# A change to a kernel

A Trainium2 kernel in raw Bass. Each change is traced through the code before it is run; then its result is given, and at the end why.

## The inputs

From the reference program:

~~~python
D_MODEL = 1024
BATCH = 1
SEQ = 256
DEPTH = 1
HEAD_DIM = 64
SB_HEADS = (D_MODEL // 2) // HEAD_DIM
DIFF_HEADS = (D_MODEL // 2) // (2 * HEAD_DIM)
SB_WIDTH = SB_HEADS * HEAD_DIM
DIFF_WIDTH = DIFF_HEADS * 2 * HEAD_DIM
MIX_WIDTH = SB_WIDTH + DIFF_WIDTH
IN_WIDTH = 3 * MIX_WIDTH
D_FF = -(-8 * D_MODEL // (3 * 256)) * 256
Q_BLOCK = 128
ROPE_THETA = 10000.0
NORM_EPS = 1e-6
SUBLN_EPS = 1e-5
DEPTH_2 = 2
N_Q_HEADS = 8
N_KV_HEADS = 2
Q_PER_KV = N_Q_HEADS // N_KV_HEADS
WINDOW = 128
ATTN_BLOCK = 128
ATTN_Q_WIDTH = N_Q_HEADS * HEAD_DIM
ATTN_KV_WIDTH = N_KV_HEADS * HEAD_DIM
N_RET_HEADS = 8
RET_KEY_DIM = 32
RET_VAL_DIM = 64
RET_CHUNK = 128
RET_QK_WIDTH = N_RET_HEADS * RET_KEY_DIM
RET_V_WIDTH = N_RET_HEADS * RET_VAL_DIM
D_FF_DENSE = 2816
N_EXPERTS = 8
TOP_K = 2
D_FF_EXPERT = 1408
N_DENSE_LAYERS = (DEPTH_2 + 1) // 2
N_MOE_LAYERS = DEPTH_2 // 2
IN_WIDTH_2 = sum(IN_SIZES)
DEEPNORM_ALPHA = (2 * DEPTH_2) ** 0.25
DEEPNORM_BETA = (8 * DEPTH_2) ** -0.25
def setup_inputs(seed=0):
    out = dict(first_inputs(seed))
    for name, value in second_inputs(seed + 1).items():
        if name != "x":
            out[name + "_2"] = value
    return out
def setup_inputs(seed=0):
    import zlib
    import numpy as np
    out = dict(_drawn_inputs(seed))
    spreads = {}
    factors = {'diff_q_norm_g': 4.317,
     'diff_k_norm_g': 5.42,
     'lambda_q1': 55.884,
     'lambda_k2': 2.822,
     'diff_subln_g': 4.792,
     'ffn_norm_g': 4.291,
     'ln_emb_g_2': 2.692,
     'ln_emb_b_2': 2.697,
     'b_gate_2': 52.355,
     'sink_logits_2': 61.75,
     'decay_fwd_2': 21.896,
     'decay_bwd_2': 22.016,
     'w_o_attn_2': 2.729,
     'router_b_2': 52.558}
    for name, (base, spread) in spreads.items():
        noise = np.random.default_rng([zlib.crc32(name.encode()), seed]).standard_normal(out[name].shape)
        drawn = base * np.exp(spread * noise) if base else spread * noise
        out[name] = jnp.asarray(drawn.astype(out[name].dtype))
    for name, factor in factors.items():
        out[name] = (out[name] * factor).astype(out[name].dtype)
    return out
~~~

## The kernel

This version passes the check below. Parts that the changes do not touch are left out, as marked.

~~~python
import math
from contextlib import ExitStack
import numpy as np
import concourse.bass as bass
from concourse import mybir
F32 = mybir.dt.float32
F32R = mybir.dt.float32r
U32 = mybir.dt.uint32
ALU = mybir.AluOpType
ACT = mybir.ActivationFunctionType
AX = mybir.AxisListType
P = 128
T = 256
TT = T // P
D = 1024
KT = D // P
# ... lines 17 to 26 left out
LOOP = PAIRS_DENSE - TAIL
# ... lines 28 to 45 left out
RAW_MOE = 2 * RING
# ... lines 47 to 104 left out
    at = 0
# ... lines 106 to 110 left out
def two_blocks(nc, A, const_dram, out):
    with ExitStack() as ctx:
        def sb(name, shape, dt=F32):
            return ctx.enter_context(nc.sbuf_tensor(name, shape, dt))
        def sem(name):
            return ctx.enter_context(nc.semaphore(name))
# ... lines 117 to 124 stand in the diff
        h_lo_t = sb("h_lo_t", [P, 2, T], F32R)
        zeros = sb("zeros", [P, 512], F32R)
        x = sb("x", [P, TT, D])
        gb = sb("gb", [P, 2, D])
        const = sb("const", list(CONST_TABLE.shape))
        small = sb("small", [P, 768])
        scr_at = nc.sbuf_base + (-nc.sbuf_base) % 32
        scr = sb("scr", [P, 16896])
        ps = ctx.enter_context(nc.psum_tensor("ps", [P, 8, 512], F32))
# ... lines 134 to 154 left out
        normed = area(14848, TT, D)
        d_a, d_e = [s_a, area(3072, 4, 384)], [s_b, area(14848, 4, 384)]
        silu_t, hid = area(4096, 2, T), area(4608, 2, T)
        def over(name, parent_at, at, n, dt=F32R):
# ... lines 159 to 161 left out
        flat = lambda v: v[:, :, :].rearrange("p k t -> p (k t)")
        wd_hi = [None, flat(mt_hi), over("wd_hi2", scr_at, 6144, UNIT)[:, :], over("wd_hi3", scr_at, 10240, UNIT)[:, :]]
        wd_lo = [None, flat(mt_lo), over("wd_lo2", scr_at, 8192, UNIT)[:, :], over("wd_lo3", scr_at, 12288, UNIT)[:, :]]
        wo_hi, wo_lo = over("wo_hi", scr_at, 5888, UNIT)[:, :], over("wo_lo", scr_at, 7936, UNIT)[:, :]
        raw_moe = [raw[:, (U_MOE + k) % RING, :] for k in range(RING)] + [area(at, UNIT) for at in (0, 2048, 4096)]
        wh_moe = [w_hi[:, (U_MOE + k) % RING, :] for k in range(RING)] + [flat(mt_hi)]
        wl_moe = [w_lo[:, (U_MOE + k) % RING, :] for k in range(RING)] + [flat(mt_lo)]
        xg_hi = [over("xg_hi0", scr_at, 6144, 1024), over("xg_hi1", scr_at, 7168, 1024)]
        xg_lo = [over("xg_lo0", scr_at, 8192, 1024), over("xg_lo1", scr_at, 9216, 1024)]
        h_hi_m = over("h_hi_m", scr_at, 10240, FT * P)
        h_lo_m = over("h_lo_m", scr_at, 10240 + FT * P, FT * P)
        y_hi = over("y_hi", scr_at, 10240 + 2 * FT * P, 1024)
        y_lo = over("y_lo", scr_at, 11264 + 2 * FT * P, 1024)
# ... lines 175 to 181 stand in the diff
        spill_told = area(16384, TT, SPILLS, 2)
        spill_of = area(16400, TT, 3, SPILLS, EXPERTS)
        spill_qty = area(16544, TT, 3, SPILLS)
        spill_in = area(16576, TT, 3, EXPERTS)
        spill_on = area(16640, SPILLS, EXPERTS)
        spill_tmp = area(16664, 3, EXPERTS)
# ... lines 188 to 200 left out
        y_mix = area(9984, 2, TT, D)
        merged = area(0, TT, D)
# ... lines 203 to 226 left out
        slot_of = sb("slot_of", [P, 2 * PASSES])[:, :].rearrange("p (e c) -> p e c", c=2)
        spill = sb("spill", [P, 2 * SPILLS], mybir.dt.int32)
        idx_u = sb("idx_u", [P, TT, 8], U32)
        slot_token = sb("slot_token", [P, PASSES], U32)
        x_dram = nc.dram_tensor("x_dram", (T, D), F32, kind="Internal").ap()
        rw_hi = sb("rw_hi", [P, KT * 8], F32R)
        rw_lo = sb("rw_lo", [P, KT * 8], F32R)
        rw_raw = sb("rw_raw", [P, KT * 8])
        rb = tiny(184, 8)
        logit_t = sb("logit_t", [EXPERTS, T])
        spare = tiny(764, 1)
        raw_landed = [sem(f"raw_landed{i}") for i in range(RING)]
        raw_moe_landed = [raw_landed[(U_MOE + k) % RING] for k in range(RING)] + [sem(f"raw_moe_landed{i}") for i in range(RING)]
        hi_ready, lo_ready, unit_used = sem("hi_ready"), sem("lo_ready"), sem("unit_used")
# ... lines 241 to 246 stand in the diff
        x_turned, xg_hi_ready, xg_ready = sem("x_turned"), sem("xg_hi_ready"), sem("xg_ready")
        y_hi_ready, y_ready, pick_ready = sem("y_hi_ready"), sem("y_ready"), sem("pick_ready")
        act_step, dve_step, pool_step = sem("act_step"), sem("dve_step"), sem("pool_step")
        x_landed = [sem(f"x_landed{t}") for t in range(TT)]
        consts_landed, small1_landed = sem("consts_landed"), sem("small1_landed")
        gb_landed, gb_used = sem("gb_landed"), sem("gb_used")
        var_ready, rstd_ready = sem("var_ready"), sem("rstd_ready")
        rows_ready, rows_turned, xt_hi_ready, xt_ready = sem("rows_ready"), sem("rows_turned"), sem("xt_hi_ready"), sem("xt_ready")
        zeroed = sem("zeroed")
        stored = sem("stored")
        S = {}
        def ev(name):
            if name not in S:
                S[name] = sem(name)
            return S[name]
        block = ctx.enter_context(nc.Block())
        class Chain:
            def __init__(self, engine, step):
                self.engine, self.step, self.n = engine, step, 0
            def __call__(self, ins):
                self.n += 1
                ins.then_inc(self.step, 1)
                self.engine.wait_ge(self.step, self.n)
        def wait_evacuated(eng, q):
# ... lines 271 to 276 stand in the diff
        def _(sp):
            sp.dma_start(x[:, 0, :], A["x"][0, 0:P, :]).then_inc(x_landed[0], 16)
            sp.dma_start(ident, const_dram[:, 0:P]).then_inc(ev("ident_landed"), 16)
            sp.dma_start(x[:, 1, :], A["x"][0, P:T, :]).then_inc(x_landed[1], 16)
            first = k_major(A["w_in"][0])[:, :, IN1[0][1]:IN1[0][1] + 256]
            whole = raw[:, 0, :].rearrange("p (k n) -> p k n", k=KT)
# ... lines 283 to 289 left out
            def fill(place, landed, first, second, width):
                for half, src in ((0, first), (1, second)):
                    dst = place[:, half * width:(half + 1) * width]
                    if len(src.shape) == 3:
                        dst = dst.rearrange("p (k n) -> p k n", k=src.shape[1])
                    elif len(src.shape) == 4:
                        dst = dst.rearrange("p (e k n) -> p e k n", e=src.shape[1], k=src.shape[2])
                    sp.dma_start(dst, src).then_inc(landed, 16)
# ... lines 298 to 329 left out
            def load_moe(m, e):
# ... lines 331 to 345 left out
                dst = raw_moe[m % RAW_MOE][:, 0:rows * width].rearrange("p (k n) -> p k n", n=width)
                sp.dma_start(dst[:, 0:2], v[:, 0:2]).then_inc(raw_moe_landed[m % RAW_MOE], 16)
                sp.dma_start(dst[:, 2:], v[:, 2:]).then_inc(raw_moe_landed[m % RAW_MOE], 16)
# ... lines 349 to 372 left out
        def _(pool):
# ... lines 374 to 379 left out
            def load_norm(n):
                if n:
                    pool.wait_ge(gb_used, n)
                for i, v in enumerate(norms[n]):
                    if v is not None:
                        pool.dma_start(gb[:, i, :], row(v, D)).then_inc(gb_landed, 16)
# ... lines 386 to 389 left out
            pool.wait_ge(unit_used, 2)
# ... lines 391 to 470 left out
        def _(act):
            link = Chain(act, act_step)
            A_ = nc.scalar.activation
            def split_hi(u, slot, count):
                act.wait_ge(raw_landed[slot], count * 32)
                if not (isinstance(u, int) and u < RING):
                    act.wait_ge(unit_used, u - RING + 1)
                A_(w_hi[:, slot, :], raw[:, slot, :], ACT.Copy).then_inc(hi_ready, 1)
            def split_to(u, dst, used):
                act.wait_ge(raw_landed[u % RING], (u // RING + 1) * 32)
                act.wait_ge(unit_used, used)
                A_(dst, raw[:, u % RING, :], ACT.Copy).then_inc(hi_ready, 1)
# ... lines 483 to 485 left out
            def evac(u, q, dst, src, func=ACT.Copy):
                act.wait_ge(unit_used, u + 1)
                A_(dst, src, func).then_inc(evacuated[q % 2], 1)
            def fetch_table(func):
                A_(spare, table("ones")[:, 0:1], func)
            def take_turned(n, t, half):
                act.wait_ge(rows_turned, 4 * n + 2 * t + half + 1)
                A_(xt_hi[:, 4 * half:4 * half + 4, t * P:(t + 1) * P],
                   ps[:, 2 + 2 * t + half, :].rearrange("p (k s) -> p k s", k=4), ACT.Copy).then_inc(xt_hi_ready, 1)
# ... lines 495 to 505 left out
            def first_norm():
# ... lines 507 to 511 left out
                A_(w_hi[:, 0, 0:1024], raw[:, 0, 0:1024], ACT.Copy).then_inc(ev("first_hi"), 1)
# ... lines 513 to 517 left out
                A_(w_hi[:, 0, 1024:2048], raw[:, 0, 1024:2048], ACT.Copy).then_inc(hi_ready, 1)
                take_turned(0, 1, 0)
                take_turned(0, 1, 1)
            def root(n, src, dst):
                act.wait_ge(ev("group_var"), n + 1)
                A_(dst, src, ACT.Sqrt).then_inc(ev("group_root"), 1)
# ... lines 524 to 526 left out
            def unit1(n):
# ... lines 528 to 531 left out
                dst = {"q": qT[:, 2 * second:2 * second + 2, :], "k": kT[:, 2 * second:2 * second + 2, :],
# ... lines 533 to 548 left out
            def sb_pv(g):
                act.wait_ge(ev("sb_pv"), g + 1)
                A_(mt_hi[:, 2 * g:2 * g + 2, :], ps[:, 6 + g, :].rearrange("p (k t) -> p k t", k=2), ACT.Copy).then_inc(ev("sb_mt_hi"), 1)
# ... lines 552 to 558 left out
            def d_t(_):
                for i in range(2):
                    act.wait_ge(ev("d_turned"), i + 1)
                    A_(dqkT[i], ps[:, 2 + 2 * i:4 + 2 * i, :].rearrange("p b (k t) -> p (b k) t", k=2), ACT.Copy).then_inc(ev("d_copied"), 1)
# ... lines 563 to 570 left out
            def d_x(g):
                act.wait_ge(ev("d_probs_turned"), g + 1)
                A_(s_c[:, 2:4, :], ps[:, 6:8, 0:384], ACT.Copy).then_inc(ev("d_probsT"), 1)
            def d_norm(_):
                for b in range(2):
                    act.wait_ge(ev("d_out_turned"), b + 1)
                    A_(mt_hi[:, 4 + 2 * b:6 + 2 * b, :], ps[:, 2 + b, :].rearrange("p (k t) -> p k t", k=2), ACT.Copy).then_inc(ev("d_mt_hi"), 1)
            def wo(n):
                act.wait_ge(unit_used, U_WO + n + 1)
# ... lines 580 to 582 left out
                act.wait_ge(ev("lam_sums"), 1)
                A_(lam2, lam2, ACT.Exp).then_inc(ev("lam_exp"), 1)
            tasks = {"unit": unit1, "sb_z": sb_z, "sb_cum": sb_cum, "sb_pv": sb_pv, "rot": rot, "d_t": d_t, "d_s": d_s,
                     "d_p": lambda g: None, "d_x": d_x, "d_pv": lambda g: None, "d_rows": lambda _: root(2, ss[:, 0:8], rs[:, 0:8]),
                     "d_norm": d_norm, "wo_half": lambda n: None, "wo": wo}
            for name, n in ORDER1:
                if (name, n) == ("rot", 0):
                    mixing_weights()
# ... lines 591 to 598 stand in the diff
                split_hi(u + 2 + RING, (s0[0] + 2) % RING, count[2])
            def counts(u0, extra):
                return [(u0 + j + RING) // RING + 1 + extra for j in range(3)]
            def ffn(u0, q0, h0):
                with act.Fori(0, LOOP) as i:
                    ffn_pair(u0 + i * 3, (u0, q0), h0 + i * 2, [i + c for c in counts(u0, 0)])
# ... lines 605 to 612 stand in the diff
                    if i + 1 < TAIL:
                        split_to(ut + 3 * i + 5, wd_hi[i + 1], ut)
                fetch_table(ACT.Sqrt)
                split_to(ut + 3 * TAIL + 2, w_hi[:, (u0 + 2) % RING, :], ut + 2 * TAIL + 1)
            norm(1)
            ffn(U_FFN1, Q_FFN1, H_FFN1)
            norm(2, fetch=False)
            def mixer(l):
                U, Q = U_MIX[l], Q_MIX[l]
                def evac_wide(n, tiles=range(TT)):
                    done = [evacuated[(Q + n - 1 + t) % 2] for t in range(TT)]
                    for t in tiles:
                        if t:
                            act.wait_ge(unit_used, U + n + 1)
# ... lines 627 to 629 left out
                        if n == 8:
                            A_(vr[:, t, :], src, ACT.Copy).then_inc(done[t], 1)
                        else:
                            A_(sg[:, n // 10, t, :], src, ACT.Silu).then_inc(done[t], 1)
                def unit(n):
                    src = ps[:, (Q + n) % 2, :]
                    two = src.rearrange("p (t c) -> p t c", t=2)
                    if n == 0:
                        evac_wide(1, [0])
                        act.wait_ge(unit_used, U + 1)
# ... lines 640 to 643 left out
                    else:
                        act.wait_ge(unit_used, U + n + 1)
                    done = evacuated[(Q + n) % 2]
                    if n in (2, 3):
                        A_(qaT[:, 2 * n - 4:2 * n - 2, :], two, ACT.Copy).then_inc(done, 1)
                    elif n == 4:
# ... lines 650 to 652 left out
                        A_(va, src[:, T:2 * T].rearrange("p (t c) -> p t c", t=2), ACT.Copy).then_inc(done, 1)
                    elif n == 5:
                        A_(qrT, two, ACT.Copy).then_inc(done, 1)
                    elif n == 6:
                        A_(krT, two, ACT.Copy, scale=32 ** -0.5).then_inc(done, 1)
# ... lines 658 to 683 left out
                def gqa_t(g):
                    act.wait_ge(ev("g_turned"), 2 * l + g + 1)
                    A_(g_t, ps[:, 2:6, :].rearrange("p h (k t) -> p h k t", k=2), ACT.Copy).then_inc(ev("g_probsT"), 1)
                def gqa_out(_):
                    for b in range(2):
                        act.wait_ge(ev("attn_turned"), 2 * l + b + 1)
                        A_(mt_hi[:, 2 * b:2 * b + 2, :], ps[:, 2 + b, :].rearrange("p (k t) -> p k t", k=2), ACT.Copy).then_inc(ev("attn_hi"), 1)
# ... lines 691 to 693 left out
                def ret_t(b):
                    act.wait_ge(ev("ret_turned"), 2 * l + b + 1)
                    A_(mt_hi[:, 4 + 2 * b:6 + 2 * b, :], ps[:, 2 + b, :].rearrange("p (k t) -> p k t", k=2), ACT.Copy).then_inc(ev("ret_hi"), 1)
                def merge(c):
                    for b in (2 * c, 2 * c + 1):
                        act.wait_ge(ev("merged_turned"), 4 * l + b + 1)
                        A_(xt_hi[:, 2 * b:2 * b + 2, :], ps[:, 2 + b, :].rearrange("p (k t) -> p k t", k=2), ACT.Copy).then_inc(ev("merged_hi"), 1)
# ... lines 701 to 728 left out
            A_(rw_hi[:, :], rw_raw[:, :], ACT.Copy).then_inc(ev("router_hi"), 1)
# ... lines 730 to 732 left out
            A_(logit_t[:, :], ps[0:EXPERTS, 2, 0:T], ACT.Copy).then_inc(ev("logit_t"), 1)
            act.wait_ge(ev("top_diff"), 1)
            A_(tw[:, :, 0:1], tw[:, :, 0:1], ACT.Exp).then_inc(ev("top_exp"), 1)
            def split_moe(m):
# ... lines 737 to 741 left out
                act.wait_ge(unit_used, U_MOE + m - W_MOE + 1 if m >= W_MOE else U_MIX[1] + 23)
                A_(wh_moe[s][:, 0:width], raw_moe[k][:, 0:width], ACT.Copy).then_inc(hi_ready, 1)
            def take_rows(e, half, bank):
                act.wait_ge(x_turned, 2 * e + half + 1)
                A_(xg_hi[e % 2][:, half * 512:half * 512 + 512], ps[:, bank, :], ACT.Copy).then_inc(xg_hi_ready, 1)
            def expert(e):
                m, u = PER_EXPERT * e, U_MOE + PER_EXPERT * e
                more = e + 1 < PASSES
                def silu(c):
                    act.wait_ge(unit_used, u + 4 * c + 2)
                    n = CHUNKS[c][1]
                    A_(silu_m[:, 0:n], ps[:, 0, 0:n], ACT.Silu).then_inc(silued, 1)
                def take_hidden(c):
                    act.wait_ge(hid_turned, 3 * e + c + 1)
                    first, n = DOWN_TILES[c]
                    A_(h_hi_m[:, first * P:(first + n) * P], ps[:, 0 if c == 2 else 2, 0:n * P], ACT.Copy).then_inc(hid_hi_m, 1)
                def take_y(c):
                    act.wait_ge(unit_used, u + 17 + c)
                    A_(y_hi[:, c * 512:c * 512 + 512], ps[:, 3 - 2 * c, :], ACT.Copy).then_inc(y_hi_ready, 1)
# ... lines 761 to 813 left out
        def _(dve):
            link = Chain(dve, dve_step)
            TTo, TS, STT, CP = nc.vector.tensor_tensor, nc.vector.tensor_scalar, nc.vector.scalar_tensor_tensor, nc.vector.tensor_copy
            def split_lo(u, slot):
                dve.wait_ge(hi_ready, u + 1)
                TTo(w_lo[:, slot, :], raw[:, slot, :], w_hi[:, slot, :].bitcast(F32), ALU.subtract).then_inc(lo_ready, 1)
# ... lines 820 to 825 left out
            def low_of(dst_lo, dst_hi, bank, wait_for, count, done):
                dve.wait_ge(wait_for, count)
                TTo(dst_lo, ps[:, bank, :].rearrange("p (k t) -> p k t", k=2), dst_hi.bitcast(F32), ALU.subtract).then_inc(done, 1)
            def part_stats(t, c):
                return nc.vector.bn_stats(stats[:, t, c, :], x[:, t, c * 512:(c + 1) * 512])
            def norm(n, rms=False, turned=True, ready=None, begun=0, early=(), after=()):
# ... lines 832 to 836 left out
                def head(t):
                    link(nc.vector.bn_aggr(mv[:, t, :], stats[:, t, :, :]))
                    if rms:
                        link(TTo(ms[:, t:t + 1], mv[:, t, 0:1], mv[:, t, 0:1], ALU.mult))
                        TS(ms[:, t:t + 1], ms[:, t:t + 1], mv[:, t, 1:2], RMS_EPS, ALU.add, ALU.add).then_inc(var_ready, 1)
                    else:
                        TS(ms[:, t:t + 1], mv[:, t, 1:2], LN_EPS, None, ALU.add).then_inc(var_ready, 1)
                def tail(t):
                    dve.wait_ge(rstd_ready, 2 * n + t + 1)
                    link(nc.vector.reciprocal(rstd[:, t:t + 1], rstd[:, t:t + 1]))
                    for c in (slice(0, 512), slice(512, D)):
                        if rms:
                            STT(normed[:, t, c], x[:, t, c], rstd[:, t:t + 1], gb[:, 0, c], ALU.mult, ALU.mult).then_inc(rows_ready, 1)
                        else:
                            link(STT(x[:, t, c], x[:, t, c], mv[:, t, 0:1], gb[:, 0, c], ALU.subtract, ALU.mult))
                            STT(x[:, t, c], x[:, t, c], rstd[:, t:t + 1], gb[:, 1, c], ALU.mult, ALU.add).then_inc(rows_ready, 1)
                def low(t, half):
                    if turned:
                        dve.wait_ge(xt_hi_ready, 4 * n + 2 * t + half + 1)
                        k, s = slice(4 * half, 4 * half + 4), slice(t * P, (t + 1) * P)
                        TTo(xt_lo[:, k, s], ps[:, 2 + 2 * t + half, :].rearrange("p (k s) -> p k s", k=4),
                            xt_hi[:, k, s].bitcast(F32), ALU.subtract).then_inc(xt_ready, 1)
# ... lines 859 to 882 left out
            def group_rstd(n, eps, width, groups):
                TS(ss[:, 0:groups], ss[:, 0:groups], 1.0 / width, eps, ALU.mult, ALU.add).then_inc(ev("group_var"), 1)
# ... lines 885 to 888 left out
            def take_low(t, half):
                dve.wait_ge(xt_hi_ready, 2 * t + half + 1)
                k, s = slice(4 * half, 4 * half + 4), slice(t * P, (t + 1) * P)
                TTo(xt_lo[:, k, s], ps[:, 2 + 2 * t + half, :].rearrange("p (k s) -> p k s", k=4),
                    xt_hi[:, k, s].bitcast(F32), ALU.subtract).then_inc(xt_ready, 1)
            def first_norm():
# ... lines 895 to 899 left out
                TS(ms[:, 0:1], ms[:, 0:1], mv[:, 0, 1:2], RMS_EPS, ALU.add, ALU.add).then_inc(var_ready, 1)
                dve.wait_ge(gb_landed, 16)
                dve.wait_ge(x_landed[1], 16)
                for t in range(TT):
                    if t:
                        dve.wait_ge(ev("second_squared"), 1)
                        TS(ms[:, 1:2], ss[:, 0:1], 1.0 / D, RMS_EPS, ALU.mult, ALU.add).then_inc(var_ready, 1)
# ... lines 907 to 912 left out
                TTo(w_lo[:, 0, 0:1024], raw[:, 0, 0:1024], w_hi[:, 0, 0:1024].bitcast(F32), ALU.subtract).then_inc(ev("first_lo"), 1)
# ... lines 914 to 919 left out
                TTo(w_lo[:, 0, 1024:2048], raw[:, 0, 1024:2048], w_hi[:, 0, 1024:2048].bitcast(F32), ALU.subtract).then_inc(lo_ready, 1)
# ... lines 921 to 925 left out
            def mixing_weights():
                dve.wait_ge(small1_landed, 16 * 7)
                link(TTo(lam4[:, 0:3:2, :], lam4[:, 0:3:2, :], lam4[:, 1:4:2, :], ALU.mult))
                nc.vector.tensor_reduce(lam2, lam4[:, 0:3:2, :], AX.X, ALU.add).then_inc(ev("lam_sums"), 1)
# ... lines 930 to 953 left out
            def sb_cum(g):
                dve.wait_ge(ev("sb_acc"), g + 1)
                TTo(s_a, ps[:, 2:6, 0:384], s_a, ALU.add).then_inc(ev("sb_sum"), 1)
# ... lines 957 to 960 left out
            def rot(i):
# ... lines 962 to 970 left out
                TTo(v, v, rt, ALU.add).then_inc(ev("rotated"), 1)
# ... lines 972 to 1003 left out
            def d_rows(_):
# ... lines 1005 to 1007 left out
                link(nc.vector.tensor_reduce(ss[:, 0:8].rearrange("p (t h) -> p t h", t=TT), sq, AX.X, ALU.add))
# ... lines 1009 to 1017 left out
            def add_unit(u, q, n, alpha):
                dve.wait_ge(unit_used, u + 1)
                v = x[:, :, n * 256:(n + 1) * 256]
                STT(v, v, alpha, ps[:, q % 2, :].rearrange("p (t c) -> p t c", t=2), ALU.mult, ALU.add).then_inc(evacuated[q % 2], 1)
# ... lines 1022 to 1030 left out
                     "wo_half": lambda n: None,
                     "wo": lambda n: add_unit(U_WO + n, 12 + n, n, 1.0)}
            for name, n in ORDER1:
                if (name, n) == ("sb_z", 0):
                    dve.wait_ge(consts_landed, 16)
                if (name, n) == ("rot", 0):
# ... lines 1037 to 1048 stand in the diff
                split_lo(u + 2 + RING, (s0[0] + 2) % RING)
            def add_acc(n, alpha):
                def part(t, c):
                    if (t, c) == (1, 1):
                        dve.wait_ge(unit_used, U_MIX[n])
                    else:
                        dve.wait_ge(acc_done, 3 * n + 2 * t + c + 1)
                    v = x[:, t, c * 512:(c + 1) * 512]
                    link(STT(v, v, alpha, ps[:, 2 + 2 * t + c, :], ALU.mult, ALU.add))
                return part
            def ffn(u0, q0, h0):
                with dve.Fori(0, LOOP) as i:
                    ffn_pair(u0 + i * 3, (u0, q0), h0 + i * 2)
                ut, ht = u0 + 3 * LOOP, h0 + 2 * LOOP
# ... lines 1063 to 1070 stand in the diff
                    if i + 1 < TAIL:
                        split_lo_to(ut + 3 * i + 5, wd_hi[i + 1], wd_lo[i + 1])
            norm(1, rms=True, begun=1, after=[U_FFN1 + 2])
            ffn(U_FFN1, Q_FFN1, H_FFN1)
            norm(2, ready=add_acc(0, 1.0), after=[U_MIX[0] + 2])
            def mixer(l):
                U, Q = U_MIX[l], Q_MIX[l]
                def unit(n):
                    if n in (12, 14, 16, 18):
                        c = (n - 12) // 2
                        dve.wait_ge(ev("b_row"), 16 * (4 * l + c + 1))
                        for t in range(TT):
                            if t:
                                dve.wait_ge(unit_used, U + n + 1)
                            else:
                                dve.wait_ge(ev("first_rows"), 7 * l + PAIRS.index(n - 1) + 1)
                            bank = (Q + n - 1 + t) % 2
                            TTo(gates[:, t, c * 512:(c + 1) * 512], ps[:, bank, :], b_row, ALU.add).then_inc(evacuated[bank], 1)
                    split_next(U + n)
                def log_decay(_):
                    dve.wait_ge(ev("lg_exp"), l + 1)
                    TS(lg_t[:, 2, :], lg_t[:, 1, :], 1.0, None, ALU.add).then_inc(ev("lg_one"), 1)
                    dve.wait_ge(ev("lg_ln"), l + 1)
                    link(TS(ss[:, 0:16], lg_t[:, 2, :], -1.0, -1.0, ALU.add, ALU.mult))
                    link(TTo(ss[:, 0:16], lg_t[:, 1, :], ss[:, 0:16], ALU.add))
                    link(nc.vector.reciprocal(rs[:, 0:16], lg_t[:, 2, :]))
                    link(TTo(ss[:, 0:16], ss[:, 0:16], rs[:, 0:16], ALU.mult))
                    link(TTo(lg, lg, ss[:, 0:16], ALU.add))
# ... lines 1099 to 1153 left out
                def ret_var(b):
                    dve.wait_ge(ev("ret_squared"), 2 * l + b + 1)
                    link(nc.vector.tensor_reduce(ss[:, 0:16].rearrange("p (w h) -> p w h", h=4), y_sq[b], AX.X, ALU.add))
                    TS(ss[:, 0:16], ss[:, 0:16], 1.0 / 64, LN_EPS, ALU.mult, ALU.add).then_inc(ev("group_var"), 1)
                def ret_norm(b):
# ... lines 1159 to 1164 left out
                    TTo(sg[:, 0, :, c], sg[:, 0, :, c], sg[:, 1, :, c], ALU.add).then_inc(ev("ret_rows"), 1)
# ... lines 1166 to 1169 left out
                def ya_out(n):
                    q, c = Q + 19 + n, slice(n * 512, n * 512 + 512)
                    dve.wait_ge(unit_used, U + 19 + n + 1)
                    dve.wait_ge(ev("gate_ready"), 2 * l + 1)
                    TTo(y_mix[:, 0, :, c], product_banks(n), gates[:, :, c], ALU.mult).then_inc(evacuated[q % 2], 1)
                def yr(n):
                    q, c = Q + 21 + n, slice(n * 512, n * 512 + 512)
                    dve.wait_ge(unit_used, U + 21 + n + 1)
                    dve.wait_ge(ev("gate_ready"), 2 * l + 2)
                    TTo(y_mix[:, 1, :, c], product_banks(n), gates[:, :, D + n * 512:D + n * 512 + 512], ALU.mult).then_inc(evacuated[q % 2], 1)
                    wait_evacuated(dve, q - 2)
                    wait_evacuated(dve, q)
                    TTo(merged[:, :, c], y_mix[:, 0, :, c], y_mix[:, 1, :, c], ALU.add).then_inc(ev("merged_rows"), 1)
# ... lines 1183 to 1185 left out
                def add_out(t, c):
                    q = Q + 23 + 2 * t + c
                    if t:
                        dve.wait_ge(unit_used, U + 26 + c)
# ... lines 1190 to 1192 left out
                    STT(v, v, ALPHA, ps[:, q % 2, :], ALU.mult, ALU.add).then_inc(evacuated[q % 2], 1)
# ... lines 1194 to 1212 left out
            dve.wait_ge(xt_ready, 4 * 6)
# ... lines 1214 to 1236 left out
            TTo(sel8[:, 0, :, :], sel8[:, 0, :, :], sel8[:, 1, :, :], ALU.add).then_inc(ev("selected"), 1)
# ... lines 1238 to 1258 left out
            def take_rows(e, half, bank):
                dve.wait_ge(xg_hi_ready, 2 * e + half + 1)
                v = slice(half * 512, half * 512 + 512)
                TTo(xg_lo[e % 2][:, v], ps[:, bank, :], xg_hi[e % 2][:, v].bitcast(F32), ALU.subtract).then_inc(xg_ready, 1)
# ... lines 1263 to 1266 left out
            def expert(e):
                m, u = PER_EXPERT * e, U_MOE + PER_EXPERT * e
                more = e + 1 < PASSES
                def gate_up(c):
                    dve.wait_ge(unit_used, u + 4 * c + 4)
# ... lines 1272 to 1352 left out
        def _(pe):
            MM, TR = nc.tensor.matmul, nc.tensor.transpose
            def product(dst, a_hi, a_lo, b_hi, b_lo, start, stop):
                MM(dst, a_hi, b_hi, start=start, stop=False)
                MM(dst, a_hi, b_lo, start=False, stop=False)
                return MM(dst, a_lo, b_hi, start=False, stop=stop)
            def weights_still(s, col, dst, xh=xt_hi, xl=xt_lo, step=256, fresh=None):
                for k in range(KT):
                    if fresh is not None and k % 4 == 0:
                        pe.wait_ge(xt_ready, 4 * fresh + 3 + k // 4 if fresh else 2 + k // 2)
                    if fresh == 0 and k == 4:
                        pe.wait_ge(lo_ready, 1)
# ... lines 1365 to 1370 stand in the diff
                    tok = slice(t * P, (t + 1) * P)
                    last = product(dst, xh[:, k0 + k, tok], xl[:, k0 + k, tok], w_hi[:, s, w], w_lo[:, s, w], start and k == 0, stop and k == nk - 1)
                return last
            def begin(u, q):
                pe.wait_ge(lo_ready, u + 1)
                if q >= 2:
# ... lines 1377 to 1395 left out
            def unit1(n):
# ... lines 1397 to 1401 left out
                for c in range(2):
                    dst = ps[:, n % 2, c * 256:(c + 1) * 256]
                    last = weights_still(s, c * P, dst, fresh=0 if n == 0 else None) if IN1[n][0] in "qk" else tokens_still(s, c, dst)
                last.then_inc(unit_used, 1)
# ... lines 1406 to 1479 left out
            def wo_half(n):
# ... lines 1481 to 1484 left out
                MM(ps[:, (12 + n) % 2, :], zeros[:, 0:P], zeros[:, :], start=True, stop=False)
                for t in range(TT):
                    for k in range(KT // 2):
                        w = slice(k * 256, k * 256 + 256)
                        tok, s = slice(t * P, (t + 1) * P), (U_WO + n) % RING
                        product(ps[:, (12 + n) % 2, t * 256:(t + 1) * 256], mt_hi[:, k, tok], mt_lo[:, k, tok],
                                w_hi[:, s, w], w_lo[:, s, w], False, False)
            def wo(n):
# ... lines 1493 to 1496 left out
                for t in range(TT):
                    for k in range(KT // 2 if n < 2 else 0, KT):
                        w = slice(k * 256, k * 256 + 256)
                        tok, s = slice(t * P, (t + 1) * P), u % RING
                        last = product(ps[:, (12 + n) % 2, t * 256:(t + 1) * 256], mt_hi[:, k, tok], mt_lo[:, k, tok],
                                       w_hi[:, s, w], w_lo[:, s, w], n >= 2 and k == 0, n >= 2 and k == KT - 1)
                if n < 2:
                    last = MM(ps[:, (12 + n) % 2, :], zeros[:, 0:P], zeros[:, :], start=False, stop=True)
                last.then_inc(unit_used, 1)
            tasks = {"unit": unit1, "sb_z": sb_z, "sb_cum": sb_cum, "sb_pv": sb_pv, "rot": lambda n: None, "d_t": d_t,
                     "d_s": d_s, "d_p": lambda n: None, "d_x": d_x, "d_pv": d_pv, "d_rows": lambda n: None, "d_norm": d_norm,
                     "wo_half": wo_half, "wo": wo}
            for name, n in ORDER1:
                tasks[name](n)
            def ffn_pair(u, s0, half_q, fresh=None):
                for j in range(2):
# ... lines 1513 to 1523 stand in the diff
                    tok = slice(t * P, (t + 1) * P)
                    for c in range(2):
                        w = slice(j * 1024 + c * 512, j * 1024 + (c + 1) * 512)
                        last = product(ps[:, 2 + 2 * t + c, :], h_hi_t[:, j, tok], h_lo_t[:, j, tok], w_hi[:, s, w], w_lo[:, s, w],
                                       fresh is not None and j == 0, False)
                    return last
                for j in range(2):
                    pe.wait_ge(evacuated[(s0[1] + j) % 2], half_q[j] + 1)
                    for t in range(TT):
                        last = down(j, t)
                last.then_inc(unit_used, 1)
            def ffn(u0, q0, fresh):
                ffn_pair(u0, (u0, q0), [(q0 + j) // 2 for j in range(2)], fresh)
                with pe.Fori(1, LOOP) as i:
                    ffn_pair(u0 + i * 3, (u0, q0), [i + (q0 + j) // 2 for j in range(2)])
                ut, norm = u0 + 3 * LOOP, fresh + 1
                def gate_up(i, j):
# ... lines 1541 to 1548 stand in the diff
                    pe.wait_ge(lo_ready, ut + 3 * i + 3)
                    tok = slice(t * P, (t + 1) * P)
                    for j in range(2):
                        pe.wait_ge(evacuated[(q0 + j) % 2], LOOP + i + 1 + (q0 + j) // 2)
                        w = slice(j * 1024 + c * 512, j * 1024 + (c + 1) * 512)
                        last = product(ps[:, 2 + 2 * t + c, :], h_tail_hi[i][:, j, tok], h_tail_lo[i][:, j, tok], hi[:, w], lo[:, w],
                                       False, i == TAIL - 1 and j == 1)
# ... lines 1556 to 1565 left out
                last.then_inc(unit_used, 1)
# ... lines 1567 to 1575 left out
                last.then_inc(unit_used, TAIL - 1)
# ... lines 1577 to 1579 left out
            def mixer(l):
                U, Q = U_MIX[l], Q_MIX[l]
# ... lines 1582 to 1588 left out
                def wide_unit(n, part):
# ... lines 1590 to 1593 left out
                    last.then_inc(unit_used, 1)
                def by_rows(n, fresh=None):
                    for t in range(TT):
                        if t and fresh is not None:
                            turn_rows(fresh, x, [1])
                        for part in range(2):
                            if fresh is not None:
                                pe.wait_ge(xt_ready, 4 * fresh + 2 * t + part + 1)
# ... lines 1602 to 1604 left out
                            if t:
                                last.then_inc(unit_used, 1)
                def unit(n):
# ... lines 1608 to 1624 left out
                    last.then_inc(unit_used, 1)
# ... lines 1626 to 1692 left out
                def half_product(n):
# ... lines 1694 to 1705 left out
                    last.then_inc(unit_used, 1)
# ... lines 1707 to 1715 left out
                def out(_):
# ... lines 1717 to 1734 left out
                    part(1, 1, True).then_inc(unit_used, 1)
                    part(2, 1, True).then_inc(unit_used, 1)
                    turn_half(3 + 2 * l, x, 0, 0)
                    part(0, 1, False).then_inc(unit_used, 1)
                    turn_half(3 + 2 * l, x, 0, 1)
                    part(3, 1, False).then_inc(unit_used, 1)
# ... lines 1741 to 1753 left out
            pe.wait_ge(xt_ready, 4 * 6)
# ... lines 1755 to 1769 left out
            MM(ps[:, 3, 16:24], ones, second, start=False, stop=True).then_inc(ev("ranked"), 1)
# ... lines 1771 to 1786 left out
            def scatter(e, c, stop=False):
                pe.wait_ge(y_ready, 2 * e + c + 1)
                pe.wait_ge(pick_ready, e + 1)
                for t in range(TT):
                    tok, v, dst = slice(t * P, (t + 1) * P), slice(c * 512, c * 512 + 512), ps[:, 4 + 2 * t + c, :]
# ... lines 1792 to 1794 left out
            def expert(e):
# ... lines 1796 to 1798 left out
                def rows(p):
                    kind, c, half = EXPERT_UNITS[p]
                    n, s = CHUNKS[c][1], (e * PER_EXPERT + p) % W_MOE
                    bank = 0 if kind == "G" else 1
# ... lines 1803 to 1818 left out
                    last.then_inc(unit_used, 1)
                def turn_hidden(c):
                    pe.wait_ge(hid_rows, 3 * e + c + 1)
                    first, n = DOWN_TILES[c]
                    bank = 0 if c == 2 else 2
# ... lines 1824 to 1830 left out
                def down(p):
# ... lines 1832 to 1843 left out
                    last.then_inc(unit_used, 1)
# ... lines 1845 to 1927 left out
~~~

## The check

Each version is built for the chip and then run in the instruction-level simulator with its race detector on. The run must end, and the outputs must be finite and agree with the reference within bounds. A version can fail by a data race, a semaphore race, a deadlock, NaN or inf, wrong values, a read of memory that it has not written, or a refusal by the build. The simulator fills memory that was never written with NaN and refuses most reads of bytes that still belong to an earlier tile.

## Change 1, to the kernel above

~~~diff
--- before.py
+++ after.py
@@ -117,8 +117,8 @@
         raw = sb("raw", [P, RING, UNIT])
         w_hi = sb("w_hi", [P, RING, UNIT], F32R)
         w_lo = sb("w_lo", [P, RING, UNIT], F32R)
-        xt_hi = sb("xt_hi", [P, KT, T], F32R)
-        xt_lo = sb("xt_lo", [P, KT, T], F32R)
+        xt = sb("xt", [P, KT, 2, T], F32R)
+        xt_hi, xt_lo = xt[:, :, 0, :], xt[:, :, 1, :]
         mt_hi = sb("mt_hi", [P, KT, T], F32R)
         mt_lo = sb("mt_lo", [P, KT, T], F32R)
         h_hi_t = sb("h_hi_t", [P, 2, T], F32R)
@@ -175,7 +175,7 @@
         silu_m = area(15872, 512)
         hid_m = const[:, 512:1024]
         pick_now = [h_hi_t[:, 0, :], h_lo_t[:, 0, :]]
-        x_rows = [flat(xt_hi)[:, 0:D].bitcast(F32), flat(xt_hi)[:, D:2 * D].bitcast(F32), flat(xt_lo)[:, 0:D].bitcast(F32)]
+        x_rows = [xt[:, 2 * i:2 * i + 2, :, :].rearrange("p k a t -> p (k a t)").bitcast(F32) for i in range(3)]
         pick = area(10240, TT, EXPERTS, P)
         told = area(12288, TT, EXPERTS, 2)
         spill_pick = area(15104, TT, SPILLS, P)
@@ -241,6 +241,7 @@
         evacuated = [sem("evacuated0"), sem("evacuated1")]
         silu_ready, hid_ready, hid_hi = sem("silu_ready"), sem("hid_ready"), sem("hid_hi")
         acc_done = sem("acc_done")
+        gate_done, gate_summed = sem("gate_done"), sem("gate_summed")
         silued, hid_rows, hid_turned = sem("silued"), sem("hid_rows"), sem("hid_turned")
         hid_hi_m, hid_pair = sem("hid_hi_m"), sem("hid_pair")
         x_stored, rows_gathered = [sem(f"x_stored{t}") for t in range(TT)], [sem(f"rows_gathered{i}") for i in range(3)]
@@ -271,6 +272,8 @@
             eng.wait_ge(evacuated[q % 2], q // 2 + 1)
         def rows_place(e):
             return (2, 1) if e == EXPERTS + 2 else (e % 2, e // 2 + 1)
+        def dense_banks(r):
+            return (ps[:, 6, :], ps[:, 7, :]) if r else (ps[:, 0, :], ps[:, 1, :])
         def k_major(w):
             return w.rearrange("(k p) n -> p k n", p=P)
         @block.sync
@@ -591,8 +594,8 @@
                 tasks[name](n)
             def ffn_pair(u, s0, h, count):
                 for j in range(2):
-                    act.wait_ge(unit_used, u + j + 1)
-                    A_(silu_t[:, j, :], ps[:, (s0[1] + j) % 2, 0:T], ACT.Silu).then_inc(silu_ready, 1)
+                    act.wait_ge(gate_summed, h + j + 1)
+                    A_(silu_t[:, j, :], silu_t[:, j, :], ACT.Silu).then_inc(silu_ready, 1)
                     act.wait_ge(hid_ready, h + j + 1)
                     A_(h_hi_t[:, j, :], hid[:, j, :], ACT.Copy).then_inc(hid_hi, 1)
                     split_hi(u + j + RING, (s0[0] + j) % RING, count[j])
@@ -605,8 +608,8 @@
                 ut, ht = u0 + 3 * LOOP, h0 + 2 * LOOP
                 for i in range(TAIL):
                     for j in range(2):
-                        act.wait_ge(unit_used, ut + 2 * i + j + 1)
-                        A_(silu_t[:, j, :], ps[:, (q0 + j) % 2, 0:T], ACT.Silu).then_inc(silu_ready, 1)
+                        act.wait_ge(gate_summed, ht + 2 * i + j + 1)
+                        A_(silu_t[:, j, :], silu_t[:, j, :], ACT.Silu).then_inc(silu_ready, 1)
                         act.wait_ge(hid_ready, ht + 2 * i + j + 1)
                         A_(h_tail_hi[i][:, j, :], hid[:, j, :], ACT.Copy).then_inc(hid_hi, 1)
                         split_to(ut + 3 * i + 3 + j, w_hi[:, (u0 + j) % RING, :], ut + 2 * i + j + 1)
@@ -1037,12 +1040,18 @@
                     mixing_weights()
                 tasks[name](n)
             residual_whole(Q_FFN1)
+            def take_sums(u, r, j, h, used=None):
+                gate, up = dense_banks(r)
+                dve.wait_ge(gate_done, h + j + 1)
+                TTo(silu_t[:, j, :], gate[:, 0:T], gate[:, T:2 * T], ALU.add).then_inc(gate_summed, 1)
+                dve.wait_ge(unit_used, u + 1 if used is None else used)
+                link(TTo(hid[:, j, :], up[:, 0:T], up[:, T:2 * T], ALU.add))
             def ffn_pair(u, s0, h):
                 for j in range(2):
                     bank = (s0[1] + j) % 2
+                    take_sums(u + j, bank, j, h)
                     dve.wait_ge(silu_ready, h + j + 1)
-                    up = ps[:, bank, T:2 * T]
-                    TTo(hid[:, j, :], up, silu_t[:, j, :], ALU.mult).then_inc(hid_ready, 1)
+                    TTo(hid[:, j, :], hid[:, j, :], silu_t[:, j, :], ALU.mult).then_inc(hid_ready, 1)
                     dve.wait_ge(hid_hi, h + j + 1)
                     TTo(h_lo_t[:, j, :], hid[:, j, :], h_hi_t[:, j, :].bitcast(F32), ALU.subtract).then_inc(evacuated[bank], 1)
                     split_lo(u + j + RING, (s0[0] + j) % RING)
@@ -1063,8 +1072,9 @@
                 for i in range(TAIL):
                     for j in range(2):
                         bank = (q0 + j) % 2
+                        take_sums(0, bank, j, ht + 2 * i, used=ut + 2 * i + j + 1)
                         dve.wait_ge(silu_ready, ht + 2 * i + j + 1)
-                        TTo(hid[:, j, :], ps[:, bank, T:2 * T], silu_t[:, j, :], ALU.mult).then_inc(hid_ready, 1)
+                        TTo(hid[:, j, :], hid[:, j, :], silu_t[:, j, :], ALU.mult).then_inc(hid_ready, 1)
                         dve.wait_ge(hid_hi, ht + 2 * i + j + 1)
                         TTo(h_tail_lo[i][:, j, :], hid[:, j, :], h_tail_hi[i][:, j, :].bitcast(F32), ALU.subtract).then_inc(evacuated[bank], 1)
                         split_lo(ut + 3 * i + 3 + j, (u0 + j) % RING)
@@ -1365,6 +1375,17 @@
                     w = slice(k * step + col, k * step + col + P)
                     last = product(dst, w_hi[:, s, w], w_lo[:, s, w], xh[:, k, :], xl[:, k, :], k == 0, k == KT - 1)
                 return last
+            def both_still(s, col, dst, fresh=None):
+                for k in range(KT):
+                    if fresh is not None and k % 4 == 0:
+                        pe.wait_ge(xt_ready, 4 * fresh + 3 + k // 4)
+                    w = slice(col + k * P, col + (k + 1) * P)
+                    if k == 0:
+                        MM(dst, w_hi[:, s, w], xt[:, k, :, :].rearrange("p a t -> p (a t)"), start=True, stop=False)
+                    last = MM(dst[:, 0:T], w_lo[:, s, w], xt_hi[:, k, :], start=False, stop=False)
+                    if k:
+                        last = MM(dst, w_hi[:, s, w], xt[:, k, :, :].rearrange("p a t -> p (a t)"), start=False, stop=k == KT - 1)
+                return last
             def tokens_still(s, t, dst, xh=xt_hi, xl=xt_lo, k0=0, nk=KT, step=256, col=0, width=256, start=True, stop=True):
                 for k in range(nk):
                     w = slice(k * step + col, k * step + col + width)
@@ -1513,11 +1534,9 @@
                     s, bank = (s0[0] + j) % RING, (s0[1] + j) % 2
                     pe.wait_ge(lo_ready, u + j + 1)
                     pe.wait_ge(evacuated[bank], half_q[j])
-                    weights_still(s, 0, ps[:, bank, 0:T], step=P, fresh=fresh if j == 0 else None)
-                    for k in range(KT):
-                        w = slice(1024 + k * P, 1024 + (k + 1) * P)
-                        last = product(ps[:, bank, T:2 * T], w_hi[:, s, w], w_lo[:, s, w], xt_hi[:, k, :], xt_lo[:, k, :], k == 0, k == KT - 1)
-                    last.then_inc(unit_used, 1)
+                    gate, up = dense_banks(bank)
+                    both_still(s, 0, gate, fresh=fresh if j == 0 else None).then_inc(gate_done, 1)
+                    both_still(s, 1024, up).then_inc(unit_used, 1)
                 s = (s0[0] + 2) % RING
                 pe.wait_ge(lo_ready, u + 3)
                 def down(j, t):
@@ -1541,8 +1560,9 @@
                     s, bank = (u0 + j) % RING, (q0 + j) % 2
                     pe.wait_ge(lo_ready, ut + 3 * i + j + 1)
                     pe.wait_ge(evacuated[bank], LOOP + i + (q0 + j) // 2)
-                    weights_still(s, 0, ps[:, bank, 0:T], step=P)
-                    weights_still(s, 1024, ps[:, bank, T:2 * T], step=P).then_inc(unit_used, 1)
+                    gate, up = dense_banks(bank)
+                    both_still(s, 0, gate).then_inc(gate_done, 1)
+                    both_still(s, 1024, up).then_inc(unit_used, 1)
                 def down(i, t, c):
                     hi = wd_hi[i] if i else w_hi[:, (u0 + 2) % RING, :]
                     lo = wd_lo[i] if i else w_lo[:, (u0 + 2) % RING, :]
~~~

### Trace

1. Hunks in order.
- `xt_hi` and `xt_lo` become strided views of one `xt` [P, KT, 2, T], with the same total bytes.
- `x_rows[i]` becomes k rows 2i and 2i+1 of `xt`.
- New semaphores `gate_done` and `gate_summed`. New `dense_banks`: r=0 gives banks 0 and 1, r=1 gives banks 6 and 7.
- ACT `ffn_pair` and tail: wait on `gate_summed`, then Silu in place on `silu_t`.
- DVE: new `take_sums`, called in `ffn_pair` and in the tail; the multiply becomes in place on `hid`.
- PE: new `both_still`, which replaces the gate and up products in the loop and the tail.

2. Layout. `xt[:, 2i:2i+2, :, :]` holds 2*2*256 = 1024 contiguous elements, which equals D. Three such blocks cover k 0 to 5, are disjoint and lie inside KT = 8. `flat` is no longer called on `xt_hi` in the printed lines. `take_turned` still slices [P, 4, 128], now with a k stride of 512. The row gathers that use `x_rows` are left out. The layout itself holds.

3. Arithmetic in `both_still`. At k=0, `MM(dst, w_hi, [xh|xl], start=True)` writes all 512 columns and clears the bank's bits. Then `w_lo * xh` adds into columns 0:256. For k=1..7 the low product comes first and the wide product second, with `stop` at k=7. Columns 0:256 hold w_hi·xh + w_lo·xh and columns 256:512 hold w_hi·xl. Their sum equals the three terms of `product`. The width of 512 fp32 is exactly one bank, and `zeros[:, :]` is already a moving operand of that width. With fresh=1 the waits are `xt_ready` 7 and 8: half 0 of both tiles, then half 1. Correct.

4. Banks. Down products use `2 + 2*t + c`, banks 2 to 5, so 0, 1, 6 and 7 do not meet them. Does r=0 overwrite bank 1 before its last reader in the first mixer is done? The wo results are added into `x` by DVE, and the fresh wait at 7 needs tile 1 turned after the norm of that `x`. That closes the entry into FFN1. Inside the loop, the rewrite of banks 0 and 1 waits `evacuated[bank]`, which DVE raises at the `h_lo_t` subtract after both of its sum reads. The earlier readers of 6 and 7, such as `ps[:, 6:8, 0:384]`, feed the output projection and are therefore also behind the norm.

5. Counts of the new semaphores. PE raises `gate_done` once per j, so two per pair, in loop and tail alike. DVE waits h+j+1 with h = h0 + 2i, and ht + 2i + j + 1 in the tail. `gate_summed` has the same cadence and ACT waits the same numbers. `unit_used` is still raised once per up product. ACT lost its own `unit_used` wait, but `split_hi(u + j + RING, ...)` waits `unit_used` at u+j+1 itself. No cycle: gate product, gate sum, Silu, while the up sum needs only PE. `silu_t[j]` in the next trip is rewritten after DVE has waited `hid_hi`, which follows the multiply through `hid_ready`. This part is sound.

6. Operands of the new sums. `TTo(silu_t[:, j, :], gate[:, 0:T], gate[:, T:2 * T], ALU.add)` takes two tensor inputs from PSUM, and so does the `up` sum. The Trainium skill's page on PSUM says a VectorE instruction may take at most one tensor input from PSUM; given two, the chip reads the second as zeros and reports no error. The lost part would be w_hi·xl, a small correction to each hidden value. Whether the builder refuses the instruction or the simulator models the zeros is not shown. This is a real defect, with H or F possible.

7. The added `link` call. `link(TTo(hid[:, j, :], up[:, 0:T], up[:, T:2 * T], ALU.add))` goes through `Chain`: `self.n += 1`, `then_inc(self.step, 1)`, `wait_ge(self.step, self.n)`. `n` is a Python counter, fixed when the body is traced. `take_sums` stands in `ffn_pair`, traced once inside `with dve.Fori(0, LOOP)`. Did the old body contain a link? Its printed lines used only `then_inc` on `hid_ready` and `evacuated`, and `split_lo` raises `lo_ready`. None did, so this hazard is new.

8. Hand run, with `dve_step` = N before the loop. The trace gives waits N+1 (j=0) and N+2 (j=1).
- Trip 0: j=0 raises to N+1 and waits N+1; j=1 raises to N+2 and waits N+2. Correct.
- Trip 1: the semaphore already stands at N+2. The j=0 sum is issued and the wait at N+1 passes at once; j=1 is the same.
- Middle trip i: the semaphore stands at N+2i or more against the same N+1.
- Last trip: likewise. D_FF is 2816, 11 pairs of 256. LOOP is `PAIRS_DENSE - TAIL` with values left out, but PE runs trip 0 apart and then `pe.Fori(1, LOOP)`, which points to at least two trips.

9. Does another wait cover the `hid` write before its read? Next is `dve.wait_ge(silu_ready, h + j + 1)`. ACT raises that after `gate_summed`, attached to the gate sum, an instruction before the up sum. It says nothing about the up sum's completion. Then `TTo(hid[:, j, :], hid[:, j, :], silu_t[:, j, :], ALU.mult)` reads what was just written. The Vector engine page of the skill warns that the DRAIN does not make a same-engine read-after-write safe and that a semaphore is needed. From trip 1 on, the pair on `hid` is unordered.

10. After the loop the damage spreads. The semaphore is 2·(LOOP−1) ahead of `n`, so tail links and the links of norm 2, for instance between `link(STT(x[:, t, c], ...))` and the following `STT`, wait for values already passed. Many dependent DVE pairs lose their ordering. The increments all come from one engine, so an unordered memory access is the more direct report than a semaphore race.

11. Weighing. The stale link wait is certain on every schedule once the loop takes its second trip, and a race detector sees it on `hid`. The two-PSUM operand would come first only if the build refuses it; the stated chip behaviour is silent, so that is the second candidate. Expected: a data race on `hid` in the second loop trip.

Verdict before the run: it fails with a data race (chance of passing: 4 in 100).

### Result

The version was refused by the build.

~~~text
AssertionError: tensor_tensor: in0 and in1 cannot both be in PSUM; an instruction reads at most one non-scalar input from PSUM (copy one to SBUF first)
  line 1084, in _: ffn(U_FFN1, Q_FFN1, H_FFN1)
  line 1070, in ffn: ffn_pair(u0 + i * 3, (u0, q0), h0 + i * 2)
  line 1052, in ffn_pair: take_sums(u + j, bank, j, h)
  line 1046, in take_sums: TTo(silu_t[:, j, :], gate[:, 0:T], gate[:, T:2 * T], ALU.add).then_inc(gate_summed, 1)
~~~

## Trying a fix

Step 6 found it: line 1046, the `gate` sum, gives `TTo` two PSUM inputs, and the `up` sum repeats that. Each low half must reach SBUF first. Steps 7 to 10 name the looped `link` behind it; loop-counted semaphores must order these dependent Vector instructions.

~~~diff
--- before.py
+++ after.py
@@ -243,4 +243,5 @@
         acc_done = sem("acc_done")
         gate_done, gate_summed = sem("gate_done"), sem("gate_summed")
+        gate_copied, up_copied, up_summed = sem("gate_copied"), sem("up_copied"), sem("up_summed")
         silued, hid_rows, hid_turned = sem("silued"), sem("hid_rows"), sem("hid_turned")
         hid_hi_m, hid_pair = sem("hid_hi_m"), sem("hid_pair")
@@ -1044,7 +1045,12 @@
                 gate, up = dense_banks(r)
                 dve.wait_ge(gate_done, h + j + 1)
-                TTo(silu_t[:, j, :], gate[:, 0:T], gate[:, T:2 * T], ALU.add).then_inc(gate_summed, 1)
+                CP(silu_t[:, j, :], gate[:, T:2 * T]).then_inc(gate_copied, 1)
+                dve.wait_ge(gate_copied, h + j + 1)
+                TTo(silu_t[:, j, :], gate[:, 0:T], silu_t[:, j, :], ALU.add).then_inc(gate_summed, 1)
                 dve.wait_ge(unit_used, u + 1 if used is None else used)
-                link(TTo(hid[:, j, :], up[:, 0:T], up[:, T:2 * T], ALU.add))
+                CP(hid[:, j, :], up[:, T:2 * T]).then_inc(up_copied, 1)
+                dve.wait_ge(up_copied, h + j + 1)
+                TTo(hid[:, j, :], up[:, 0:T], hid[:, j, :], ALU.add).then_inc(up_summed, 1)
+                dve.wait_ge(up_summed, h + j + 1)
             def ffn_pair(u, s0, h):
                 for j in range(2):
~~~

Each sum now reads one PSUM half and one SBUF half, and every dependent pair waits for a count that advances with `h`, so no `Chain` count goes stale in the loop. Three semaphores are added. The main risks are code not yet built, namely `both_still` and the left-out users of the strided `xt` views, and later readers of banks 6 and 7. The counts follow the cadence of `silu_ready`, so a pass is more likely than not. Chance of passing: 72 in 100.

The patched version passed the check.

The run confirms that the patched version builds and passes the check; it was not run on a chip. The patch cures the fault and keeps the wide products and the split banks, at the price of two extra Vector copies per `j`. Both sums are mended for loop and tail, since both call `take_sums`. The low half need not be the one that is copied: the rule asks only that one of the two inputs be in SBUF. No run tested the new semaphores in place of `link` alone, so that hunk is not proven.

## Why change 1 failed

A `tensor_tensor` may take at most one tensor input from PSUM: the builder enforces this, and the Trainium skill's PSUM page gives the same limit. Before the change the multiply read `up` from PSUM and `silu_t` from SBUF, and each product was summed by the PE inside its own bank columns, so no Vector instruction needed two PSUM inputs.

On a chip. The build refuses this version, so no program exists and nothing reaches a chip.

The trace in hindsight. Step 6 quoted the refused instruction and the right rule, then left open whether the builder would refuse it, and step 11 ranked it below a race. The check itself names "a refusal by the build" among the ways a version fails. A build refusal comes before any trip of the loop, so the rule in step 6 deserved first place.

Steps 7 to 10 describe a second fault. `Chain` fixes `n` while `dve.Fori` traces its body once, so the wait on `hid` is stale from the second trip, and the increments end 2·(LOOP−1) ahead. The arithmetic agrees with the printed code, but the effect was not run. Step 11 ranked it first as the reported outcome, which it could not be before a successful build. The patched version lacks it: `up_summed` is waited on at `h + j + 1`, which moves with the loop.

To carry over. When a change gives a VectorE instruction two tensor inputs, resolve both to their memory. If both lie in PSUM, in one bank or in two, and the instruction is not one that the PSUM page exempts, rank that above any race, since the build comes before the run. If a wait helper with a Python counter is moved into a `Fori` body, check that its count moves with the trip.
